# A change to a kernel

A Trainium2 kernel in Tile. Each change is traced through the code before it is run; then its result is given, and at the end why.

## The inputs

From the reference program:

~~~python
D_MODEL = 1024
BATCH = 1
SEQ = 256
DEPTH = 2
CHUNK = 64
Q_BLOCK = 128
PLE_DIM = 256
D_FF = 2816
CONV_DIM = 512
CONV_GROUPS = 8
CONV_K = 3
N_HEADS = 8
NOPE_DIM = 128
ROPE_DIM = 64
V_DIM = 128
Q_LORA = 384
KV_LORA = 256
ROPE_THETA = 10000.0
EPS = 1e-6
QK_DIM = NOPE_DIM + ROPE_DIM
ATTN_SCALE = QK_DIM ** -0.5
IN_SPLITS = (CONV_DIM, CONV_DIM, CONV_DIM, Q_LORA, KV_LORA, ROPE_DIM, D_MODEL, D_MODEL)
IN_COLS = sum(IN_SPLITS)
GLA_HEADS = 4
GLA_DK = D_MODEL // 2 // GLA_HEADS
GLA_DV = D_MODEL // GLA_HEADS
GLA_GATE_RANK = 16
GLA_TAU = 16.0
GLA_CHUNK = 64
NSA_HEADS = 16
NSA_GROUPS = 4
NSA_HPG = NSA_HEADS // NSA_GROUPS
NSA_HEAD_DIM = D_MODEL // NSA_HEADS
CMP_BLOCK = 32
CMP_STRIDE = 16
CMP_HIDDEN = 256
SLC_BLOCK = 64
SLC_TOP_N = 16
WINDOW = 512
ROPE_THETA_2 = 500000.0
ROT_DIM = NSA_HEAD_DIM // 4
N_EXPERTS = 16
N_EXPERT_GROUPS = 4
EXPERTS_PER_GROUP = N_EXPERTS // N_EXPERT_GROUPS
TOP_K = 2
D_FF_EXPERT = D_MODEL // 4
DN_ALPHA = (2 * DEPTH) ** 0.25
def setup_inputs(seed=0):
    out = dict(first_inputs(seed))
    for name, value in second_inputs(seed + 1).items():
        if name != "x":
            out[name + "_2"] = value
    return out
def setup_inputs(seed=0):
    import zlib
    import numpy as np
    out = dict(_drawn_inputs(seed))
    spreads = {}
    factors = {'nsa_cmp_pe_2': 2.721}
    for name, (base, spread) in spreads.items():
        noise = np.random.default_rng([zlib.crc32(name.encode()), seed]).standard_normal(out[name].shape)
        drawn = base * np.exp(spread * noise) if base else spread * noise
        out[name] = __import__('jax').numpy.asarray(drawn.astype(out[name].dtype))
    for name, factor in factors.items():
        out[name] = (out[name] * factor).astype(out[name].dtype)
    return out
~~~

## The kernel

This version passes the check below. Parts that the changes do not touch are left out, as marked.

~~~python
import math
from contextlib import ExitStack
import numpy as np
import concourse.bass as bass
import concourse.tile as tile
from concourse import mybir
from concourse._compat import with_exitstack
F32 = mybir.dt.float32
F32R = mybir.dt.float32r
I32 = mybir.dt.int32
AF = mybir.ActivationFunctionType
ALU = mybir.AluOpType
AX = mybir.AxisListType
P = 128
S = 256
D = 1024
DFF = 2816
NEG = -1e30
EPS = 1e-6
LN_EPS = 1e-5
ATTN_SCALE = 192 ** -0.5
# ... lines 22 to 27 stand in the diff
    cols, at = [], {}
    def put(name, a):
        a = np.asarray(a, np.float32).reshape(a.shape[0], -1)
        full = np.zeros((P, a.shape[1]), np.float32)
        full[:a.shape[0]] = a
        at[name] = (sum(c.shape[1] for c in cols), a.shape[1])
        cols.append(full)
    i = np.arange(P)
    put("ident", np.eye(P))
# ... lines 37 to 46 left out
    same = i[None, :] // 64 == i[:, None] // 64
# ... lines 48 to 52 left out
    inv2 = np.power(f32(500000.0), -np.arange(8, dtype=f32) * f32(2.0 / 16)).astype(f32)
    def tab(pos):
        ang = pos.astype(f32)[..., None] * inv2
        return np.cos(ang).astype(f32), np.sin(ang).astype(f32)
    c, s = tab(i[:, None] + P * np.arange(2)[None, :])
    put("nsa_cos", c)
    put("nsa_sin", s)
    c, s = tab(np.tile(np.arange(16) * 16 + 31, 4))
    put("cmp_cos", c)
# ... lines 62 to 67 stand in the diff
    _CONST["at"] = at
    return _CONST["arr"], _CONST["at"]
def dram(ap, offset, dims):
    return bass.AP(tensor=ap.tensor, offset=ap.offset + offset, ap=[list(d) for d in dims])
class Piece:
    def __init__(self, hi, lo, kk, cols):
        self.hi, self.lo, self.kk, self.cols = hi, lo, kk, cols
class Stream:
# ... lines 76 to 80 left out
    def add(self, key, kk, cols, parts, split=True):
        assert kk * cols <= WP, (key, kk, cols)
        self.specs.append((key, kk, cols, parts, split))
    def _load(self):
        key, kk, cols, parts, split = self.specs[self.ld]
        raw = self.raw_pool.tile([P, WP], F32, name="raw", tag="raw")
        for c0, width, src in parts:
            dst = raw[:, :kk * cols].rearrange("p (k c) -> p k c", k=kk)[:, :, c0:c0 + width]
# ... lines 89 to 91 left out
    def _split(self):
        key, kk, cols, parts, split = self.specs[self.sp]
        raw = self.raws.pop(self.sp)
        n = kk * cols
        if split:
            hi = self.hi_pool.tile([P, WP], F32R, name="hi", tag="hi")
            self.nc.scalar.activation(hi[:, :n], raw[:, :n], AF.Copy)
            lo = self.lo_pool.tile([P, WP], F32R, name="lo", tag="lo")
# ... lines 100 to 117 left out
class Rows:
# ... lines 119 to 123 left out
    def hi(self, k):
        p, j = self.idx[k]
        return p.hi[:, j, :]
    def lo(self, k):
        p, j = self.idx[k]
        return p.lo[:, j, :]
@with_exitstack
def kernel_body(ctx: ExitStack, tc: tile.TileContext, a, out, at, dbg=None):
# ... lines 132 to 139 left out
    nat = pool("nat", 2)
    gains = pool("gains", 2)
    work = pool("work", 2)
    def phase(name):
        return tc.tile_pool(name=name, bufs=2, reuse_waits="tile")
    sm = pool("sm", 6)
    psum = pool("psum", 2, space=bass.MemoryType.PSUM)
    def ps(tag, shape=(P, 512)):
        return psum.tile(list(shape), F32, name="ps_" + tag, tag=tag, bufs={"acc": 4, "mm": 2, "tp": 2}[tag])
    def b8(shape, dt=F32, name="b8"):
        return big.tile(shape, dt, name=name, tag="b8")
    def small(n, dt=F32, p=P):
        return sm.tile([p, n], dt, name=f"sm{n}", tag=f"sm{n}")
    st = Stream(nc, raw_pool, hi_pool, lo_pool, 11, 7)
    ncols = a["consts"].shape[1]
    const = cpool.tile([P, ncols], F32, name="const")
    def C(name):
        o, n = at[name]
        return const[:, o:o + n]
    ident = C("ident")
    mhalf = cpool.tile([P, 8], F32, name="mhalf")
    nc.vector.memset(mhalf, -0.5)
    ones = cpool.tile([1, P], F32, name="ones")
    nc.vector.memset(ones, 1.0)
# ... lines 164 to 166 left out
    def plan_cols(key, w, rows, c0, cols, kk=2):
        ld = w.shape[-1]
        nk = rows // P
        k = 0
        while k < nk:
# ... lines 172 to 185 stand in the diff
                                        [[2 * DFF, P], [P * 2 * DFF, 2], [1, 256]])) for j in range(2)]
        def dn(c, k):
            return [(0, D, dram(w_down, (c * 256 + k * P) * D, [[D, P], [P * D, 1], [1, D]]))]
        return gu, dn
    def moe_weights(wg, wu, wd):
        def gu(e, k):
            return [(256 * j, 256, dram(w, e * D * 256 + k * P * 256, [[256, P], [P * 256, 2], [1, 256]]))
                    for j, w in enumerate((wg, wu))]
        def dn(e, k):
            return [(0, D, dram(wd, e * 256 * D + k * P * D, [[D, P], [P * D, 1], [1, D]]))]
        return gu, dn
# ... lines 197 to 220 left out
    for n in range(2):
        plan_cols(f"gv{n}", w, D, 1024 + n * 512, 512)
    plan_cols("gr0", w, D, 2048, 528, 1)
    plan_cols("gq", w, D, 0, 512)
    plan_cols("gk", w, D, 512, 512)
    plan_cols("gr1", w, D, 2576, 512)
    for n in range(2):
# ... lines 228 to 234 stand in the diff
    plan_cols("nkw", w, D, 2048, 560, 1)
    plan_cols("nkc", w, D, 1024, 512)
    for n in range(2):
        plan_cols(f"nq{n}", w, D, n * 512, 512)
    for x in "kv":
        w1, w2 = a[f"nsa_w_cmp_{x}1_2"][0], a[f"nsa_w_cmp_{x}2_2"][0]
        for j in range(4):
            st.add("c1" + x, 4, 256, [(0, 256, dram(w1, j * 4 * P * 256, [[256, P], [P * 256, 4], [1, 256]]))], False)
        st.add("c2" + x, 2, 64, [(0, 64, dram(w2, 0, [[64, P], [P * 64, 2], [1, 64]]))], False)
# ... lines 244 to 246 left out
    def rows(key, n):
        return Rows([st.take(key) for _ in range(n)])
    def mm3(o, lh, ll, rh, rl, first, last):
        nc.tensor.matmul(o, lhsT=lh, rhs=rh, start=first, stop=False)
        nc.tensor.matmul(o, lhsT=lh, rhs=rl, start=False, stop=False)
        nc.tensor.matmul(o, lhsT=ll, rhs=rh, start=False, stop=last)
    def tok(x, k, t):
        return x[:, k, t * P:(t + 1) * P]
    def unit(o, xT, w, t, c0=0, cols=512):
# ... lines 256 to 259 left out
    def unit_T(o, xT, w, c0, ap=None):
        n = len(w)
        for k in range(n):
# ... lines 263 to 265 left out
            xh, xl = xT[0][:, k, :], xT[1][:, k, :]
# ... lines 267 to 269 left out
    def split_out(hi, lo, src):
        nc.scalar.activation(hi, src, AF.Copy)
        nc.vector.tensor_sub(lo, src, hi.bitcast(F32))
    def new_T(nk=8):
        return b8([P, nk, S], F32R, "xTh"), b8([P, nk, S], F32R, "xTl")
    def to_T(x, xT, t, k0, nk):
        for k in range(0, nk, 4):
            n = min(4, nk - k)
            p = ps("tp")
            for j in range(n):
                nc.tensor.transpose(p[:, j * P:(j + 1) * P], x[:, (k + j) * P:(k + j + 1) * P], ident)
            src = p[:, :n * P].rearrange("p (k c) -> p k c", k=n)
            split_out(xT[0][:, k0 + k:k0 + k + n, t * P:(t + 1) * P],
                      xT[1][:, k0 + k:k0 + k + n, t * P:(t + 1) * P], src)
    def bcast(src, n, tag="gain"):
# ... lines 285 to 295 left out
        nc.scalar.activation(y, x, AF.Square, accum_out=ss)
# ... lines 297 to 299 left out
        y = nat.tile([P, D], F32, name="hn", tag="hn")
        rms(h[:, t, :], gain, D, y)
        to_T(y, xT, t, 0, 8)
    def ffn(fp, key, xT, nch, finish, gate=None, after=None):
        acc = [[ps("acc") for n in range(2)] for t in range(2)]
        wgu, wdn, act, actT = {}, {}, {}, {}
        def gu(c, t):
            if t == 0:
                wgu[c] = rows(key + "gu", 4)
            p = ps("mm")
            unit(p, xT, wgu[c], t)
            sg = fp.tile([P, 256], F32, name="sg", tag="sg", bufs=3)
            nc.scalar.activation(sg, p[:, :256], AF.Silu)
            x = fp.tile([P, 256], F32, name="act", tag="act", bufs=3)
            if gate is None:
                nc.vector.tensor_mul(x, sg, p[:, 256:])
            else:
                nc.vector.scalar_tensor_tensor(x, p[:, 256:], gate(c, t), sg, op0=ALU.mult, op1=ALU.mult)
            act[c, t] = x
        def tr(c, t):
            if t == 0:
                actT[c] = (fp.tile([P, 2, S], F32R, name="aTh", tag="aTh"),
                           fp.tile([P, 2, S], F32R, name="aTl", tag="aTl"))
            to_T(act.pop((c, t)), actT[c], t, 0, 2)
        def down(c, t):
            if c not in wdn:
                wdn[c] = rows(key + "dn", 2)
            for n in range(2):
                for k in range(2):
                    mm3(acc[t][n], tok(actT[c][0], k, t), tok(actT[c][1], k, t),
                        wdn[c].hi(k)[:, n * 512:(n + 1) * 512], wdn[c].lo(k)[:, n * 512:(n + 1) * 512],
                        c == 0 and k == 0, c == nch - 1 and k == 1)
        units = [(c, t) for c in range(nch) for t in range(2)]
        for i, u in enumerate(units):
            gu(*u)
            if i >= 1:
                tr(*units[i - 1])
            if i == len(units) - 1:
                break
            if i >= 2:
                down(*units[i - 2])
        down(*units[-3]) if nch > 1 else None
        down(*units[-2])
        finish(0, acc[0])
        tr(*units[-1])
# ... lines 345 to 350 stand in the diff
    for t in range(2):
        nc.scalar.dma_start(h[:, t, :], dram(a["x"], t * P * D, [[D, P], [1, D]]))
    gain0 = bcast(a["ffn1_norm"][0], D)
    nc.scalar.dma_start(const, a["consts"])
    pos_i = res.tile([P, 2], I32, name="pos_i")
    nc.gpsimd.dma_start(pos_i, dram(a["positions"], 0, [[1, P], [P, 2]]))
    st.pump()
    xT = new_T()
# ... lines 359 to 372 left out
        for shift, dst in ((0.0, rope_s), (0.25, rope_c)):
# ... lines 374 to 389 left out
    p = ps("tp")
    nc.tensor.transpose(p[:, :24], cw_n, ident[:24, :24])
    nc.vector.tensor_copy(convw, p[:, :24])
    def rope(wp, dst, x, cos, sin, G, half):
# ... lines 394 to 401 left out
        nc.vector.tensor_add(dst[:, :, 1, :], A[:np_, :, 1, :], B[:np_, :, 0, :])
    def half_update(t, acc):
        for n in range(2):
            hh = h[:, t, n * 512:(n + 1) * 512]
            nc.vector.scalar_tensor_tensor(hh, acc[n], 0.5, hh, op0=ALU.mult, op1=ALU.add)
    def then_norm(gain, xT):
        def finish(t, acc):
            half_update(t, acc)
            norm_T(gain, t, xT)
# ... lines 411 to 416 stand in the diff
            qcT = (ma.tile([P, 3, S], F32R, name="qcTh", tag="qcTh", bufs=1),
                   ma.tile([P, 3, S], F32R, name="qcTl", tag="qcTl", bufs=1))
            kvT = (ma.tile([P, 2, S], F32R, name="kvTh", tag="kvTh", bufs=1),
                   ma.tile([P, 2, S], F32R, name="kvTl", tag="kvTl", bufs=1))
            krT = mp.tile([P, S], F32, name="krT", tag="krT", bufs=1)
            for t in range(2):
                p1, p2 = ps("acc"), ps("acc")
                unit(p1[:, :384], uT, w, t, 0, 384)
                unit(p2[:, :320], uT, w, t, 384, 320)
                y = nat.tile([P, D], F32, name="hn", tag="hn")
                rms(p1[:, :384], qg, 384, y[:, :384])
                to_T(y[:, :384], qcT, t, 0, 3)
                rms(p2[:, :256], kg, 256, y[:, 384:640])
                to_T(y[:, 384:640], kvT, t, 0, 2)
                kr = y[:, 640:768].rearrange("p (g c) -> p g c", g=2)
                nc.scalar.activation(kr, p2[:, None, 256:320].to_broadcast([P, 2, 64]), AF.Copy)
                kr4 = kr.rearrange("p g (x c) -> p g x c", x=2)
                rope(ma, kr4, kr4, rope_c[:, t, :], rope_s[:, t, :], 2, 32)
# ... lines 435 to 440 stand in the diff
            for m in range(0, 4, 2):
                p = ps("acc")
                for j in range(2):
                    unit_T(p[:, j * S:(j + 1) * S], uT, w, (m + j) * P)
                nc.scalar.activation(cT[:, m:m + 2, :], p.rearrange("p (m s) -> p m s", m=2), AF.Copy)
            w = rows(f"mB{i}2", 4)
            for m in range(0, 4, 2):
                p = ps("acc")
# ... lines 449 to 452 left out
            for m in range(4):
                cw = lambda j: convw[:, i * 12 + j * 4 + m:i * 12 + j * 4 + m + 1]
                nc.vector.tensor_scalar(y[:, m, :], z[:, m, :], cw(2), None, op0=ALU.mult)
                for j in (1, 0):
                    d = 2 - j
                    nc.vector.scalar_tensor_tensor(y[:, m, d:], z[:, m, :S - d], cw(j), y[:, m, d:],
                                                   op0=ALU.mult, op1=ALU.add)
            byT2 = b8([P, 2, 4, S], F32R, "byT")
            byT = (byT2[:, 0], byT2[:, 1])
            w = rows(f"mB{i}0", 4)
            for m in range(0, 4, 2):
                p = ps("acc")
                for j in range(2):
# ... lines 466 to 471 stand in the diff
                w = rows(f"uq{i}{hf}", 3)
                for t in range(2):
                    p = ps("mm")
                    for k in range(3):
                        sel = lambda x: x.rearrange("p (g c) -> p g c", g=4)[:, :, 128:192]
                        mm3(p[:, :256], tok(qcT[0], k, t), tok(qcT[1], k, t), sel(w.hi(k)), sel(w.lo(k)),
# ... lines 478 to 481 left out
                    pt = ps("tp")
# ... lines 483 to 487 left out
                    p = ps("mm")
# ... lines 489 to 494 left out
            for hf in range(2):
                w = rows(f"ukv{i}{hf}", 2)
                for m in range(0, 4, 2):
                    p = ps("mm")
# ... lines 499 to 501 left out
                for t in range(2):
                    p = ps("mm")
                    for k in range(2):
                        sel = lambda x: x.rearrange("p (g c) -> p g c", g=4)[:, :, 128:256]
# ... lines 506 to 511 stand in the diff
            wg = {}
            def gate_unit(j):
                n, t = divmod(j, 2)
                if t == 0:
                    wg[n] = rows(f"mG{i}{n}", 4)
                p = ps("acc")
                unit(p, uT, wg[n], t)
                sl = sig[n // 2][:, t, (n % 2) * 512:(n % 2 + 1) * 512]
                nc.scalar.activation(sl, p, AF.Tanh, scale=0.5)
                nc.vector.tensor_scalar(sl, sl, 0.5, 0.5, op0=ALU.mult, op1=ALU.add)
            probs = {}
            def scores(hd):
                b = 64 * (hd % 2)
                p = ps("mm")
                nm, sums = small(2), small(2)
                x = mb.tile([P, 384], F32, name="probs", tag="probs")
                for t in range(2):
                    ke = P * (t + 1)
                    sl = slice(0, P) if t == 0 else slice(P, 384)
# ... lines 531 to 536 left out
                for t in range(2):
                    sl = slice(0, P) if t == 0 else slice(P, 384)
                    nc.scalar.activation(x[:, sl], x[:, sl], AF.Exp, bias=nm[:, t:t + 1],
                                         accum_out=sums[:, t:t + 1])
                r = small(2)
                nc.vector.reciprocal(r, sums)
                for t in range(2):
                    sl = slice(0, P) if t == 0 else slice(P, 384)
                    nc.vector.tensor_scalar(x[:, sl], x[:, sl], r[:, t:t + 1], None, op0=ALU.mult)
                probs[hd] = x
            def mix(hd):
                x = probs.pop(hd)
                pt = ps("tp")
# ... lines 550 to 552 left out
                nc.scalar.activation(xT, pt[:, :384], AF.Copy)
                po = ps("acc")
                nc.tensor.matmul(po[:, :S], lhsT=v[:, 0, hd * P:(hd + 1) * P], rhs=xT[:, :256], start=True, stop=False)
                nc.tensor.matmul(po[:, P:S], lhsT=v[:, 1, hd * P:(hd + 1) * P], rhs=xT[:, 256:], start=False, stop=True)
                split_out(oT[0][:, hd, :], oT[1][:, hd, :], po[:, :S])
            scores(0)
            for hd in range(8):
                if hd < 7:
# ... lines 561 to 566 stand in the diff
                p = ps("acc")
                unit(p, byT, w, t)
                sl = sig[0][:, t, n * 512:(n + 1) * 512]
                nc.vector.tensor_mul(sl, sl, p)
        mT = new_T()
        for n in range(2):
            w = rows(f"mo{i}{n}", 4)
            for t in range(2):
                p = ps("acc")
# ... lines 576 to 579 left out
                nc.vector.tensor_add(s1, s1, s0)
                to_T(s1, mT, t, n * 4, 4)
        xT = new_T()
# ... lines 583 to 588 stand in the diff
                p = ps("acc")
                unit(p, xT, w, t)
                hh = h[:, t, n * 512:(n + 1) * 512]
                nc.vector.tensor_add(hh, hh, p)
# ... lines 593 to 598 stand in the diff
            for t in range(2):
                p = ps("acc")
                unit(p, pT, w, t)
                proj[n, t] = p
        for n in range(2):
            w = rows(f"pg{i}{n}", 4)
            for t in range(2):
                p = ps("mm")
# ... lines 607 to 610 left out
                hh = h[:, t, n * 512:(n + 1) * 512]
# ... lines 612 to 628 left out
                pn = nat.tile([P, D], F32, name="hn", tag="hn")[:, :256]
# ... lines 630 to 645 left out
                    y = nat.tile([P, D], F32, name="hn", tag="hn")
# ... lines 647 to 652 left out
    def layer_norm(t, acc, g, b, xT):
        y = nat.tile([P, D], F32, name="hn", tag="hn")
        stats = work.tile([P, 2, 6], F32, name="bst", tag="bst")
        for n in range(2):
            sl = slice(n * 512, (n + 1) * 512)
            nc.vector.scalar_tensor_tensor(y[:, sl], h[:, t, sl], ALPHA, acc[n], op0=ALU.mult, op1=ALU.add)
            nc.vector.bn_stats(stats[:, n, :], y[:, sl])
        ag = small(2)
        nc.vector.bn_aggr(ag, stats)
        v = small(1)
        nc.vector.tensor_scalar(v, ag[:, 1:2], LN_EPS, None, op0=ALU.add)
        r = small(1)
        nc.gpsimd.tensor_tensor(r, v, mhalf[:, :1], op=ALU.pow)
        for n in range(2):
            sl = slice(n * 512, (n + 1) * 512)
            nc.vector.scalar_tensor_tensor(y[:, sl], y[:, sl], ag[:, 0:1], g[:, sl], op0=ALU.subtract, op1=ALU.mult)
            nc.vector.scalar_tensor_tensor(h[:, t, sl], y[:, sl], r, b[:, sl], op0=ALU.mult, op1=ALU.add)
            if xT is not None:
                to_T(h[:, t, sl], xT, t, n * 4, 4)
# ... lines 672 to 677 stand in the diff
            acc = []
            for n in range(2):
                p = ps("acc")
# ... lines 681 to 691 stand in the diff
            s, bi = small(16), small(16)
# ... lines 693 to 703 stand in the diff
            top2 = small(1)
            nc.vector.tensor_reduce(top2, oh, axis=AX.X, op=ALU.max)
            nc.vector.tensor_scalar(oh, oh, top2, None, op0=ALU.is_equal)
            m, cand, sel = small(16), small(16), small(16)
            oh3 = oh[:, :, None].to_broadcast([P, 4, 4])
            m3 = m.rearrange("p (g e) -> p g e", g=4)
            pen = small(4)
            nc.vector.tensor_scalar(pen, oh, 1e30, -1e30, op0=ALU.mult, op1=ALU.add)
            nc.vector.tensor_mul(m3, b3, oh3)
            nc.vector.tensor_add(m3, m3, pen[:, :, None].to_broadcast([P, 4, 4]))
            for rnd in range(2):
                top, first = small(1), small(1)
                nc.vector.tensor_reduce(top, m, axis=AX.X, op=ALU.max)
                nc.vector.scalar_tensor_tensor(cand, m, top, C("first16"), op0=ALU.is_equal, op1=ALU.mult)
                nc.vector.tensor_reduce(first, cand, axis=AX.X, op=ALU.max)
                if rnd == 0:
                    nc.vector.tensor_scalar(sel, cand, first, None, op0=ALU.is_equal)
                    nc.vector.scalar_tensor_tensor(m, sel, -2e30, m, op0=ALU.mult, op1=ALU.add)
                else:
                    nc.vector.scalar_tensor_tensor(sel, cand, first, sel, op0=ALU.is_equal, op1=ALU.add)
            gt, tot, rt = small(16), small(1), small(1)
# ... lines 725 to 741 stand in the diff
        bup = gp.tile([1, 512], F32, name="bup", tag="bup", bufs=1)
        nc.gpsimd.dma_start(bup, dram(a["gla_b_gate_2"], 0, [[512, 1], [1, 512]]))
        ng = bcast(a["gla_norm_g_2"], 256)
        v = b8([P, 2, D], F32, "v")
        rs = b8([P, 2, D], F32, "rs")
        wv = [rows(f"gv{n}", 4) for n in range(2)]
        for t in range(2):
            for n in range(2):
                p = ps("acc")
                unit(p, xT, wv[n], t)
                nc.scalar.activation(v[:, t, n * 512:(n + 1) * 512], p, AF.Copy)
        def r_part(p, t, n):
            sl = rs[:, t, n * 512:(n + 1) * 512]
# ... lines 755 to 760 stand in the diff
        glT = gp.tile([16, S], F32, name="glT", tag="glT", bufs=1)
        nc.vector.tensor_copy(glT, p[:16, :S])
        la = b8([P, 2, 512], F32, "la")
        for t in range(2):
            p = ps("mm")
            nc.tensor.matmul(p, lhsT=glT[:, t * P:(t + 1) * P], rhs=wup, start=True, stop=False)
            nc.tensor.matmul(p, lhsT=ones, rhs=bup, start=False, stop=True)
            e = nat.tile([P, D], F32, name="hn", tag="hn")
            nc.scalar.activation(e[:, :512], p, AF.Abs)
            nc.scalar.activation(e[:, :512], e[:, :512], AF.Exp, scale=-1.0)
            nc.scalar.activation(e[:, :512], e[:, :512], AF.Ln, bias=1.0)
            nc.vector.scalar_tensor_tensor(la[:, t, :], p, 0.0, e[:, :512], op0=ALU.min, op1=ALU.subtract)
        for t in range(2):
# ... lines 774 to 779 stand in the diff
            for m in range(0, 4, 2):
                p = ps("acc")
                for x in range(2):
                    unit_T(p[:, x * S:(x + 1) * S], xT, w, (m + x) * P)
                nc.scalar.activation(qk[:, j, m:m + 2, :], p.rearrange("p (m s) -> p m s", m=2), AF.Copy,
                                     scale=128 ** -0.5 if j == 0 else 1.0)
        eb = b8([P, 2, 4, S], F32, "eb")
        kd = b8([P, 2, 4, S], F32, "kd")
        decay = gp.tile([P, 4, 4], F32, name="decay", tag="decay", bufs=1)
        kdn = gp.tile([P, 2, 4, P], F32, name="kdn", tag="kdn", bufs=1)
        for t in range(2):
            p = ps("mm")
# ... lines 792 to 799 left out
            last = gp.tile([P, 4, 2], F32, name="blast", tag="blast")
            nc.vector.tensor_copy(last, p4[:, :, :, 63])
            nc.scalar.activation(decay[:, :, 2 * t:2 * t + 2], last, AF.Exp)
            d4 = kd[:, 0, :, ts].rearrange("p h (c s) -> p h c s", c=2)
            nc.vector.tensor_sub(d4, last[:, :, :, None].to_broadcast([P, 4, 2, 64]), p4)
# ... lines 805 to 808 left out
            pt = ps("tp")
            for hd in range(4):
# ... lines 811 to 816 stand in the diff
        for t in range(2):
            p = ps("mm")
            ts = slice(t * P, (t + 1) * P)
# ... lines 820 to 824 left out
        for n in range(3):
# ... lines 826 to 828 left out
            for hp in range(2):
                p = ps("acc")
# ... lines 831 to 834 left out
                if n == 0:
                    nc.scalar.activation(cur[:, 2 * hp:2 * hp + 2, :], p.rearrange("p (h d) -> p h d", h=2), AF.Copy)
                else:
                    for x in range(2):
                        hd = 2 * hp + x
                        nc.vector.scalar_tensor_tensor(cur[:, hd, :], states[n][:, hd, :], decay[:, hd, n:n + 1],
                                                       p[:, x * 256:(x + 1) * 256], op0=ALU.mult, op1=ALU.add)
            states[n + 1] = cur
        w = rows("gr1", 4)
        for t in range(2):
# ... lines 845 to 850 stand in the diff
            y = nat.tile([P, D], F32, name="hn", tag="hn")
            for hp in range(2):
                p = ps("acc")
# ... lines 854 to 868 left out
            for hd in range(4):
                sl = slice(hd * 256, (hd + 1) * 256)
# ... lines 871 to 874 left out
    def nsa(np_, xT, yT):
# ... lines 876 to 879 left out
        pt = ps("tp")
# ... lines 881 to 885 left out
        for br, (key, npc) in enumerate((("nks", 4), ("nkw", 8))):
            w = rows(key, npc)
            for t in range(2):
                p = ps("acc")
# ... lines 890 to 896 left out
                pt = ps("tp")
                for g in range(4):
                    nc.tensor.transpose(pt[:, g * P:(g + 1) * P], kd[:, g].rearrange("p u d -> p (u d)"), ident)
                nc.scalar.activation(kT[:, br, :, t * P:(t + 1) * P], pt.rearrange("p (g c) -> p g c", g=4), AF.Copy)
                if br == 1:
                    p = ps("mm")
# ... lines 903 to 908 stand in the diff
            X[x] = b8([P, 16, 4, 16], F32, "X" + x)
            nc.vector.memset(X[x][:, :, :, 15:16], 0.0)
            x2[x] = nat.tile([P, D], F32, name="hn", tag="hn").rearrange("p (g s) -> p g s", g=4)
        for t in range(2):
            p = ps("acc")
            unit(p, xT, w, t)
            for j, x in enumerate("kv"):
                kd = np_.tile([P, 4, 2, 64], F32, name="kd", tag="kd")
                nc.scalar.activation(kd, p[:, j * 256:(j + 1) * 256].rearrange("p (g d) -> p g d", g=4)[:, :, None, :]
                                     .to_broadcast([P, 4, 2, 64]), AF.Copy)
                pt = ps("tp")
                for g in range(4):
                    nc.tensor.transpose(pt[:, g * P:(g + 1) * P], kd[:, g].rearrange("p u d -> p (u d)"), ident)
                p3 = pt.rearrange("p (g s) -> p g s", g=4)
                nc.scalar.activation(x2[x][:64, :, t * P:(t + 1) * P], p3[:64], AF.Copy)
                nc.vector.tensor_copy(x2[x][64:, :, max(t * P - 1, 0):(t + 1) * P - 1], p3[64:, :, 1 - t:])
        for x in "kv":
# ... lines 926 to 931 stand in the diff
            w = rows(f"nq{n}", 4)
            for t in range(2):
                p = ps("acc")
                unit(p, xT, w, t)
                q = qn_[:, t, n * 512:(n + 1) * 512]
                nc.scalar.activation(q, p, AF.Copy, scale=0.125)
                q8 = q.rearrange("p (h d) -> p h d", h=8)[:, :, 0:16].rearrange("p g (x c) -> p g x c", x=2)
                rope(np_, q8, q8, cos[:, t, :], sin[:, t, :], 8, 8)
                pt = ps("tp")
# ... lines 941 to 946 stand in the diff
        h1T = hv[:, 1, :512].rearrange("p (c g u b) -> p c g u b", c=2, g=4, u=4)
        for x in "kv":
            w1 = Rows([st.take("c1" + x) for _ in range(4)])
            p = ps("acc")
            for c in range(16):
                nc.tensor.matmul(p[:64, :256], lhsT=X[x][:, c].rearrange("p g b -> p (g b)"), rhs=w1.hi(c),
# ... lines 953 to 955 left out
            pt = ps("tp")
            for c in range(2):
                nc.tensor.transpose(pt[:, c * 64:(c + 1) * 64], h1[:, c * P:(c + 1) * P], ident[:64, :64])
            for c in range(2):
                src = pt[:, c * 64:(c + 1) * 64]
# ... lines 961 to 966 left out
            p = ps("acc")
            if x == "k":
# ... lines 969 to 974 left out
                pt = ps("tp")
                nc.tensor.transpose(pt[:, :64], kc.rearrange("p u d -> p (u d)"), ident[:64, :64])
                nc.vector.tensor_copy(kcT, pt[:, :64].rearrange("p (g b) -> p g b", g=4))
            else:
                for g in range(4):
                    for c in range(2):
                        nc.tensor.matmul(p[:64, g * 64:(g + 1) * 64],
                                         lhsT=h1T[:, c, g].rearrange("p u b -> p (u b)"),
                                         rhs=w2.hi(c), start=c == 0, stop=c == 1)
# ... lines 984 to 989 stand in the diff
            p3 = [ps("mm")[:, :P].rearrange("p (h b) -> p h b", h=8) for _ in range(2)]
            for hd in range(16):
# ... lines 992 to 994 left out
            x = np_.tile([P, 16, 16], F32, name="pc", tag="pc", bufs=1)
            mk = C("cmp_mask").rearrange("p (t b) -> p t b", t=2)[:, t, None, :].to_broadcast([P, 8, 16])
# ... lines 997 to 1000 left out
            nc.vector.tensor_sub(x, x, mx[:, :, None].to_broadcast([P, 16, 16]))
            nc.scalar.activation(x, x, AF.Exp)
            nc.vector.tensor_reduce(sums, x, axis=AX.X, op=ALU.add)
            nc.vector.reciprocal(wt, sums)
            nc.vector.scalar_tensor_tensor(wt, wt, C("cmp_any")[:, t:t + 1], g4[:, t, :, 0], op0=ALU.mult, op1=ALU.mult)
            nc.vector.tensor_mul(x, x, wt[:, :, None].to_broadcast([P, 16, 16]))
            pt = ps("tp")
            for g in range(4):
# ... lines 1009 to 1014 stand in the diff
        def scores(hd):
            b, g = 64 * (hd % 2), hd // 4
# ... lines 1017 to 1019 left out
            for t in range(2):
                ke = P * (t + 1)
                p = ps("mm")
# ... lines 1023 to 1030 left out
                for br in range(2):
                    nc.scalar.activation(x[:, br, :], x[:, br, :], AF.Exp, bias=nm[:, t, br:br + 1],
                                         accum_out=sums[:, t, br:br + 1])
# ... lines 1034 to 1042 left out
        def mix(hd):
            g, b = hd // 4, 64 * (hd % 2)
            if hd % 2 == 0:
                po[0] = ps("acc")
# ... lines 1047 to 1050 left out
            pt1, pt2 = ps("tp"), ps("tp")
# ... lines 1052 to 1064 left out
            if hd % 2 == 1:
                split_out(oT[0][:, hd // 2, :], oT[1][:, hd // 2, :], po[0][:, :S])
# ... lines 1067 to 1070 left out
            mix(hd)
        proj_ln("no", oT, 1, yT)
    yT = new_T()
# ... lines 1074 to 1087 stand in the diff
        'gla_norm_g_2', 'gla_w_out_2', 'nsa_w_in_2', 'nsa_w_cmp_k1_2', 'nsa_w_cmp_k2_2', 'nsa_w_cmp_v1_2',
        'nsa_w_cmp_v2_2', 'nsa_cmp_pe_2', 'nsa_w_out_2', 'moe_w_router_2', 'moe_b_router_2', 'moe_w_gate_2',
        'moe_w_up_2', 'moe_w_down_2', 'ln_g_2', 'ln_b_2']
# ... lines 1091 to 1094 left out
    consts, at = _constants()
# ... lines 1096 to 1106 left out
~~~

## The check

Each version is built for the chip and then run in the instruction-level simulator with its race detector on. The run must end, and the outputs must be finite and agree with the reference within bounds. A version can fail by a data race, a semaphore race, a deadlock, NaN or inf, wrong values, a read of memory that it has not written, or a refusal by the build. The simulator fills memory that was never written with NaN and refuses most reads of bytes that still belong to an earlier tile. Tile gives a tile its slot at its first write; tiles of one tag take their slots in the order in which the code first writes them, while other ready work may be reordered; a deadlock over slots is found when the kernel is built.

## Change 1, to the kernel above

~~~diff
--- before.py
+++ after.py
@@ -22,6 +22,7 @@
 ALPHA = 4 ** 0.25
 WP = 1024
 _CONST = {}
+MARK = lambda n: None
 def _constants():
     if _CONST:
         return _CONST["arr"], _CONST["at"]
@@ -62,6 +63,9 @@
     put("cmp_sin", s)
     r = np.arange(64)
     put("blockdiag", (r[:, None] // 16 == np.arange(4)[None, :]).astype(np.float32))
+    put("iota", np.broadcast_to(i.astype(np.float32), (P, P)))
+    put("before", (i[:, None] < i[None, :]).astype(np.float32))
+    put("ones", np.ones((P, P)))
     put("first4", np.broadcast_to(4.0 - np.arange(4), (P, 4)))
     put("first16", np.broadcast_to(16.0 - np.arange(16), (P, 16)))
     _CONST["arr"] = np.ascontiguousarray(np.concatenate(cols, 1))
@@ -172,14 +176,14 @@
             n = min(kk, nk - k)
             st.add(key, n, cols, [(0, cols, dram(w, k * P * ld + c0, [[ld, P], [P * ld, n], [1, cols]]))])
             k += n
-    def plan_ffn(key, gu, down, nch):
-        for c in range(nch + 1):
+    def plan_ffn(key, gu, down, nch, lag=1):
+        for c in range(nch + lag):
             if c < nch:
                 for k in range(0, 8, 2):
                     st.add(key + "gu", 2, 512, gu(c, k))
-            if c:
+            if c >= lag:
                 for k in range(2):
-                    st.add(key + "dn", 1, D, down(c - 1, k))
+                    st.add(key + "dn", 1, D, down(c - lag, k))
     def ffn_weights(w_gu, w_down):
         def gu(c, k):
             return [(256 * j, 256, dram(w_gu, k * P * 2 * DFF + j * DFF + c * 256,
@@ -228,7 +232,7 @@
         plan_cols(f"go{n}", a["gla_w_out_2"][0], D, n * 512, 512)
     def plan_moe(i):
         plan_cols(f"rt{i}", a["moe_w_router_2"], D, 0, 16, 8)
-        plan_ffn(f"me{i}", *moe_weights(a["moe_w_gate_2"][i], a["moe_w_up_2"][i], a["moe_w_down_2"][i]), 16)
+        plan_ffn(f"me{i}", *moe_weights(a["moe_w_gate_2"][i], a["moe_w_up_2"][i], a["moe_w_down_2"][i]), 16, 2)
     plan_moe(0)
     w = a["nsa_w_in_2"][0]
     plan_cols("nks", w, D, 1536, 512)
@@ -345,6 +349,7 @@
         down(*units[-1])
         finish(1, acc[1])
     def dump(name):
+        MARK("after " + name)
         if dbg is not None and name in dbg:
             for t in range(2):
                 nc.gpsimd.dma_start(dbg[name][t * P:(t + 1) * P, :], h[:, t, :])
@@ -411,6 +416,7 @@
         return finish
     def mixer(mp, i, uT, gain_next):
         with phase("mixa") as ma:
+            MARK("mA")
             qg = bcast(a["q_norm"][i], 384)
             kg = bcast(a["kv_norm"][i], 256)
             w = rows(f"mA{i}", 8)
@@ -435,6 +441,7 @@
                 pt = ps("tp")
                 nc.tensor.transpose(pt[:, :P], y[:, 640:768], ident)
                 nc.vector.tensor_copy(krT[:, t * P:(t + 1) * P], pt[:, :P])
+            MARK("mConv")
             cT = nat.tile([P, D], F32, name="hn", tag="hn").rearrange("p (m s) -> p m s", m=4)
             z = nat.tile([P, D], F32, name="hn", tag="hn").rearrange("p (m s) -> p m s", m=4)
             w = rows(f"mB{i}1", 4)
@@ -466,6 +473,7 @@
                     unit_T(p[:, j * S:(j + 1) * S], uT, w, (m + j) * P)
                 nc.vector.tensor_mul(y[:, m:m + 2, :], y[:, m:m + 2, :], p.rearrange("p (m s) -> p m s", m=2))
                 split_out(byT[0][:, m:m + 2, :], byT[1][:, m:m + 2, :], y[:, m:m + 2, :])
+            MARK("mUp")
             qn = b8([P, 8, S], F32, "qn")
             qrT = mp.tile([P, 4, S], F32, name="qrT", tag="qrT", bufs=1)
             for hf in range(2):
@@ -506,6 +514,7 @@
                         mm3(p, tok(kvT[0], k, t), tok(kvT[1], k, t), sel(w.hi(k)), sel(w.lo(k)), k == 0, k == 1)
                     nc.scalar.activation(v[:, t, hf * 512:(hf + 1) * 512], p, AF.Copy)
         with phase("mixb") as mb:
+            MARK("mAttn")
             sig = [b8([P, 2, D], F32, "sig") for _ in range(2)]
             oT = new_T()
             mask = C("mla_mask")
@@ -561,6 +570,7 @@
                     scores(hd + 1)
                 gate_unit(hd)
                 mix(hd)
+        MARK("mOut")
         for n in range(2):
             w = rows(f"co{i}{n}", 2)
             for t in range(2):
@@ -583,6 +593,7 @@
         out_proj(f"wo{i}", mT, lambda t: norm_T(gain_next, t, xT))
         return xT
     def out_proj(key, xT, then):
+        MARK("out_proj")
         for n in range(2):
             w = rows(f"{key}{n}", 4)
             for t in range(2):
@@ -593,6 +604,7 @@
                 if n == 1:
                     then(t)
     def ple(pp, i, xT, pT, then):
+        MARK("ple")
         proj = {}
         for n in range(2):
             w = rows(f"pp{i}{n}", 1)
@@ -672,6 +684,7 @@
     def ln_params(i, j):
         return bcast(a["ln_g_2"][i, j], D), bcast(a["ln_b_2"][i, j], D)
     def proj_ln(key, xT, i, yT):
+        MARK("proj_ln")
         g, b = ln_params(i, 0)
         ws = [rows(f"{key}{n}", 4) for n in range(2)]
         for t in range(2):
@@ -681,11 +694,11 @@
                 unit(p, xT, ws[n], t)
                 acc.append(p)
             layer_norm(t, acc, g, b, yT)
-    def moe(i, xT, yT):
+    def moe(fp, i, xT, last):
         rb = bcast(a["moe_b_router_2"], 16, "rb")
-        g, b = ln_params(i, 1)
+        g_ln, b_ln = ln_params(i, 1)
         w = rows(f"rt{i}", 1)
-        gates = {}
+        gates, hot = {}, {}
         def router(t):
             p = ps("mm")
             unit(p[:, :16], xT, w, t, 0, 16)
@@ -693,11 +706,13 @@
             nc.scalar.activation(s, p[:, :16], AF.Sigmoid)
             nc.vector.tensor_add(bi, s, rb)
             b3 = bi.rearrange("p (g e) -> p g e", g=4)
-            pr = work.tile([P, 4, 6], F32, name="pairs", tag="pairs")
+            pr = fp.tile([P, 4, 6], F32, name="pairs", tag="pairs")
             nc.vector.tensor_add(pr[:, :, 0:3], b3[:, :, 0:3], b3[:, :, 1:4])
             nc.vector.tensor_add(pr[:, :, 3:5], b3[:, :, 0:2], b3[:, :, 2:4])
             nc.vector.tensor_add(pr[:, :, 5:6], b3[:, :, 0:1], b3[:, :, 3:4])
-            gs, top, oh = small(4), small(1), small(4)
+            gs, top = small(4), small(1)
+            hg = fp.tile([P, 4], F32, name="hg", tag="hg", bufs=2)
+            oh = hg
             nc.vector.tensor_reduce(gs, pr, axis=AX.X, op=ALU.max)
             nc.vector.tensor_reduce(top, gs, axis=AX.X, op=ALU.max)
             nc.vector.scalar_tensor_tensor(oh, gs, top, C("first4"), op0=ALU.is_equal, op1=ALU.mult)
@@ -725,17 +740,180 @@
             nc.vector.tensor_mul(gt, s, sel)
             nc.vector.tensor_reduce(tot, gt, axis=AX.X, op=ALU.add)
             nc.vector.reciprocal(rt, tot)
-            gg = work.tile([P, 16], F32, name="gates", tag="gates", bufs=2)
+            gg = fp.tile([P, 16], F32, name="gates", tag="gates", bufs=2)
             nc.vector.tensor_scalar(gg, gt, rt, None, op0=ALU.mult)
-            gates[t] = gg
-        for t in range(2):
+            gates[t], hot[t] = gg, hg
+        xh, xl = b8([P, 2, D], F32R, "xh"), b8([P, 2, D], F32R, "xl")
+        OHs = b8([P, 2, 2 * 512], F32R, "OH")
+        OH = OHs[:, 0].rearrange("p (t g s) -> p t g s", t=2, g=4)
+        OHT = OHs[:, 1].rearrange("p (g s) -> p g s", g=4)
+        pos = fp.tile([P, 2], F32, name="pos", tag="pos", bufs=1)
+        for t in range(2):
+            split_out(xh[:, t], xl[:, t], h[:, t, :])
             router(t)
-        def finish(t, acc):
-            layer_norm(t, acc, g, b, yT)
-            if yT is None:
+            p = ps("mm")
+            nc.tensor.matmul(p[:, :4], lhsT=C("before"), rhs=hot[t], start=True, stop=t == 0)
+            if t:
+                nc.tensor.matmul(p[:, :4], lhsT=C("ones"), rhs=hot[0], start=False, stop=True)
+            junk = small(4)
+            nc.vector.scalar_tensor_tensor(junk, p[:, :4], 1.0, hot[t], op0=ALU.mult, op1=ALU.mult,
+                                           accum_out=pos[:, t:t + 1])
+            eq = fp.tile([P, P], F32, name="eq", tag="eq", bufs=1)
+            nc.vector.tensor_scalar(eq, C("iota"), pos[:, t:t + 1], None, op0=ALU.is_equal)
+            nc.vector.tensor_mul(OH[:, t], eq[:, None, :].to_broadcast([P, 4, P]),
+                                 hot[t][:, :, None].to_broadcast([P, 4, P]))
+        p = ps("mm")
+        for t in range(2):
+            nc.tensor.matmul(p[:, :4], lhsT=C("ones"), rhs=hot[t], start=t == 0, stop=t == 1)
+        over, top = fp.tile([P, 4], F32, name="over", tag="over", bufs=1), small(1)
+        nc.vector.tensor_reduce(top, p[:, :4], axis=AX.X, op=ALU.max)
+        nc.vector.tensor_scalar(over, p[:, :4], float(P), None, op0=ALU.is_gt)
+        count = fp.tile([1, 1], I32, name="count", tag="count", bufs=1)
+        nc.vector.tensor_copy(count, top[:1, :])
+        xg = [[b8([P, 4, 512], F32R, "xg") for _ in range(2)] for _ in range(2)]
+        for c in range(8):
+            for j, src in enumerate((xh, xl)):
+                p = ps("acc")
+                for t in range(2):
+                    nc.tensor.matmul(p, lhsT=src[:, t, c * P:(c + 1) * P], rhs=OH[:, t].rearrange("p g s -> p (g s)"),
+                                     start=t == 0, stop=t == 1)
+                dst = xg[c // 4][j][:, c % 4, :]
+                if j == 0:
+                    nc.scalar.activation(dst, p, AF.Copy)
+                else:
+                    nc.vector.tensor_copy(dst, p)
+        p = ps("mm")
+        for g in range(4):
+            for t in range(2):
+                nc.tensor.matmul(p[:, 4 * g:4 * g + 4], lhsT=OH[:, t, g, :].bitcast(F32),
+                                 rhs=gates[t][:, 4 * g:4 * g + 4], start=t == 0, stop=t == 1)
+        gslot = fp.tile([P, 16], F32, name="gslot", tag="gslot", bufs=1)
+        nc.vector.tensor_copy(gslot, p[:, :16])
+        for t in range(2):
+            pt = ps("tp")
+            for g in range(4):
+                nc.tensor.transpose(pt[:, g * P:(g + 1) * P], OH[:, t, g, :].bitcast(F32), ident)
+            nc.scalar.activation(OHT[:, :, t * P:(t + 1) * P], pt.rearrange("p (g s) -> p g s", g=4), AF.Copy)
+        wgu, wdn, act, actT, acc, ys = {}, {}, {}, {}, {}, {}
+        def gu(e):
+            wgu[e] = rows(f"me{i}gu", 4)
+            g = e // 4
+            p = ps("mm")
+            for k in range(8):
+                sl = lambda j: xg[k // 4][j][:, k % 4, g * P:(g + 1) * P]
+                mm3(p, sl(0), sl(1), wgu[e].hi(k), wgu[e].lo(k), k == 0, k == 7)
+            sg = fp.tile([P, 256], F32, name="sg", tag="sg", bufs=3)
+            nc.scalar.activation(sg, p[:, :256], AF.Silu)
+            x = fp.tile([P, 256], F32, name="act", tag="act", bufs=3)
+            nc.vector.scalar_tensor_tensor(x, p[:, 256:], gslot[:, e:e + 1], sg, op0=ALU.mult, op1=ALU.mult)
+            act[e] = x
+        def tr(e):
+            aT = (fp.tile([P, 2, P], F32R, name="aTh", tag="aTh"), fp.tile([P, 2, P], F32R, name="aTl", tag="aTl"))
+            to_T(act.pop(e), aT, 0, 0, 2)
+            actT[e] = aT
+        def down(e):
+            wd = rows(f"me{i}dn", 2)
+            g = e // 4
+            if e % 4 == 0:
+                acc[g] = [ps("acc") for _ in range(2)]
+            aT = actT.pop(e)
+            for n in range(2):
+                for k in range(2):
+                    mm3(acc[g][n], aT[0][:, k, :], aT[1][:, k, :], wd.hi(k)[:, n * 512:(n + 1) * 512],
+                        wd.lo(k)[:, n * 512:(n + 1) * 512], e % 4 == 0 and k == 0, e % 4 == 3 and k == 1)
+            if e % 4 == 3:
+                ys[g] = b8([P, 2, D], F32R, "ys")
+                for n in range(2):
+                    sl = slice(n * 512, (n + 1) * 512)
+                    split_out(ys[g][:, 0, sl], ys[g][:, 1, sl], acc[g][n])
+        def overflow():
+            oh = fp.tile([P, 2, P], F32, name="ohv", tag="ohv", bufs=1)
+            for t in range(2):
+                ov, ps_ = small(1), small(1)
+                junk = small(4)
+                nc.vector.scalar_tensor_tensor(junk, over, 1.0, hot[t], op0=ALU.mult, op1=ALU.mult, accum_out=ov)
+                nc.vector.tensor_scalar(ps_, pos[:, t:t + 1], -float(P), None, op0=ALU.add)
+                nc.vector.tensor_scalar(oh[:, t], C("iota"), ps_, ov, op0=ALU.is_equal, op1=ALU.mult)
+            xv = nat.tile([P, D], F32, name="hn", tag="hn")
+            for c in range(8):
+                p = ps("tp")
+                for t in range(2):
+                    nc.tensor.matmul(p[:, :P], lhsT=h[:, t, c * P:(c + 1) * P], rhs=oh[:, t], start=t == 0, stop=t == 1)
+                nc.vector.tensor_copy(xv[:, c * P:(c + 1) * P], p[:, :P])
+            p = ps("tp")
+            for t in range(2):
+                nc.tensor.matmul(p[:, :16], lhsT=oh[:, t], rhs=gates[t], start=t == 0, stop=t == 1)
+            gv = fp.tile([P, 16], F32, name="gv", tag="gv", bufs=1)
+            nc.vector.tensor_copy(gv, p[:, :16])
+            accv = [ps("acc") for _ in range(2)]
+            gu_w, dn_w = moe_weights(a["moe_w_gate_2"][i], a["moe_w_up_2"][i], a["moe_w_down_2"][i])
+            for e in range(16):
+                p = ps("mm")
+                for k in range(0, 8, 2):
+                    wv = fp.tile([P, 2, 512], F32, name="wv", tag="wv", bufs=1)
+                    for c0, width, src in gu_w(e, k):
+                        nc.gpsimd.dma_start(wv[:, :, c0:c0 + width], src)
+                    for j in range(2):
+                        nc.tensor.matmul(p, lhsT=xv[:, (k + j) * P:(k + j + 1) * P], rhs=wv[:, j, :],
+                                         start=k + j == 0, stop=k + j == 7)
+                sg = fp.tile([P, 256], F32, name="sg", tag="sg", bufs=3)
+                nc.scalar.activation(sg, p[:, :256], AF.Silu)
+                x = fp.tile([P, 256], F32, name="act", tag="act", bufs=3)
+                nc.vector.scalar_tensor_tensor(x, p[:, 256:], gv[:, e:e + 1], sg, op0=ALU.mult, op1=ALU.mult)
+                pt = ps("tp")
+                for k in range(2):
+                    nc.tensor.transpose(pt[:, k * P:(k + 1) * P], x[:, k * P:(k + 1) * P], ident)
+                xt = fp.tile([P, 256], F32, name="sg", tag="sg", bufs=3)
+                nc.vector.tensor_copy(xt, pt[:, :256])
+                for k in range(2):
+                    wv = fp.tile([P, 2, 512], F32, name="wv", tag="wv", bufs=1)
+                    for c0, width, src in dn_w(e, k):
+                        nc.gpsimd.dma_start(wv.rearrange("p n c -> p (n c)")[:, None, :], src)
+                    for n in range(2):
+                        nc.tensor.matmul(accv[n], lhsT=xt[:, k * P:(k + 1) * P], rhs=wv[:, n, :],
+                                         start=e == 0 and k == 0, stop=e == 15 and k == 1)
+            yv = nat.tile([P, D], F32, name="hn", tag="hn")
+            for n in range(2):
+                nc.vector.tensor_copy(yv[:, n * 512:(n + 1) * 512], accv[n])
+            for t in range(2):
+                pt = ps("tp")
+                nc.tensor.transpose(pt[:, :P], oh[:, t], ident)
+                ot = fp.tile([P, 256], F32, name="sg", tag="sg", bufs=3)
+                nc.vector.tensor_copy(ot[:, :P], pt[:, :P])
+                for n in range(2):
+                    p = ps("mm")
+                    nc.tensor.matmul(p, lhsT=ot[:, :P], rhs=yv[:, n * 512:(n + 1) * 512], start=True, stop=True)
+                    hh = h[:, t, n * 512:(n + 1) * 512]
+                    nc.vector.scalar_tensor_tensor(hh, p, 1.0 / ALPHA, hh, op0=ALU.mult, op1=ALU.add)
+        E = mybir.EngineType
+        for e in range(16):
+            gu(e)
+            if e >= 1:
+                tr(e - 1)
+            if e >= 2:
+                down(e - 2)
+            if e == 4:
+                n_top = nc.values_load(count[0:1, 0:1], engines=(E.Pool, E.Activation, E.PE, E.DVE))
+                with tc.If(n_top > P):
+                    overflow()
+        tr(15)
+        down(14)
+        down(15)
+        yT = None if last else new_T()
+        for t in range(2):
+            out_acc = []
+            for n in range(2):
+                p = ps("acc")
+                for g in range(4):
+                    for j in range(2):
+                        nc.tensor.matmul(p, lhsT=OHT[:, g, t * P:(t + 1) * P],
+                                         rhs=ys[g][:, j, n * 512:(n + 1) * 512],
+                                         start=g == 0 and j == 0, stop=g == 3 and j == 1)
+                out_acc.append(p)
+            layer_norm(t, out_acc, g_ln, b_ln, yT)
+            if last:
                 nc.sync.dma_start(dram(out, t * P * D, [[D, P], [1, D]]), h[:, t, :])
-        with phase("moe") as fp:
-            ffn(fp, f"me{i}", xT, 16, finish, gate=lambda e, t: gates[t][:, e:e + 1])
+        return yT
     def gla(gp, xT, yT):
         wup = gp.tile([16, 512], F32, name="wup", tag="wup", bufs=1)
         nc.gpsimd.dma_start(wup, dram(a["gla_w_gate_up_2"], 0, [[512, 16], [1, 512]]))
@@ -755,6 +933,7 @@
             nc.scalar.activation(sl, p, AF.Silu)
             s3 = sl.rearrange("p (h d) -> p h d", h=2)
             nc.vector.tensor_mul(s3, s3, ng[:, None, :].to_broadcast([P, 2, 256]))
+        MARK("gla_gate")
         w = rows("gr0", 8)
         p = ps("mm")
         unit_T(p[:, :S], xT, w, 0)
@@ -774,6 +953,7 @@
             p = ps("acc")
             unit(p, xT, w, t, 16, 512)
             r_part(p, t, 0)
+        MARK("gla_qk")
         qk = b8([P, 2, 4, S], F32, "qkT")
         for j, key in enumerate(("gq", "gk")):
             w = rows(key, 4)
@@ -811,6 +991,7 @@
                 nc.tensor.transpose(pt[:, hd * P:(hd + 1) * P], kd[:, 0, hd, ts], ident)
             nc.vector.tensor_copy(kdn[:, t], pt.rearrange("p (h s) -> p h s", h=4))
         qd, kneg = eb[:, 0], kd[:, 1]
+        MARK("gla_attn")
         sT = b8([P, 2, 4, P], F32, "sT")
         nc.vector.memset(sT, 0.0)
         tri = C("gla_tri").bitcast(I32)[:, None, :].to_broadcast([P, 4, P])
@@ -845,6 +1026,7 @@
             p = ps("acc")
             unit(p, xT, w, t, 0, 512)
             r_part(p, t, 1)
+        MARK("gla_o")
         oT = new_T()
         for t in range(2):
             po, ss = [], small(4)
@@ -903,6 +1085,7 @@
                     unit(p[:, :48], xT, w, t, 512, 48)
                     nc.scalar.activation(gt[:, t, :], p[:, :48], AF.Tanh, scale=0.5)
                     nc.vector.tensor_scalar(gt[:, t, :], gt[:, t, :], 0.5, 0.5, op0=ALU.mult, op1=ALU.add)
+        MARK("nsa_kc")
         w = rows("nkc", 4)
         X, x2 = {}, {}
         for x in "kv":
@@ -926,6 +1109,7 @@
             for c in range(16):
                 nc.vector.tensor_scalar(X[x][:, c, :, :15], x2[x][:, :, 2 * c:2 * c + 225:16], pe[:, c:c + 1], None,
                                         op0=ALU.add)
+        MARK("nsa_q")
         qn_ = b8([P, 2, D], F32, "q")
         qT = b8([P, 8, S], F32, "qT")
         for n in range(2):
@@ -941,6 +1125,7 @@
                 for j in range(4):
                     nc.tensor.transpose(pt[:, j * P:(j + 1) * P], q[:, j * P:(j + 1) * P], ident)
                 nc.vector.tensor_copy(qT[:, n * 4:n * 4 + 4, t * P:(t + 1) * P], pt.rearrange("p (g c) -> p g c", g=4))
+        MARK("nsa_cmp")
         kcT = np_.tile([P, 4, 16], F32, name="kcT", tag="kcT", bufs=1)
         hv = b8([P, 2, 1024], F32, "hv")
         vblk = hv[:64, 0].rearrange("p (g h d) -> p g h d", g=4, h=4)
@@ -984,6 +1169,7 @@
                 nc.vector.tensor_mul(
                     vblk, p[:64, :256].rearrange("p (g d) -> p g d", g=4)[:, :, None, :].to_broadcast([64, 4, 4, 64]),
                     C("blockdiag")[:64, None, :, None].to_broadcast([64, 4, 4, 64]))
+        MARK("nsa_cb")
         g4 = gt.rearrange("p t (h b) -> p t h b", b=3)
         pcT = b8([64, 4, S], F32, "pcT")
         for t in range(2):
@@ -1009,6 +1195,7 @@
                 nc.tensor.transpose(pt[:64, g * P:(g + 1) * P], x[:, 4 * g:4 * g + 4, :].rearrange("p h b -> p (h b)"),
                                     ident)
             nc.vector.tensor_copy(pcT[:, :, t * P:(t + 1) * P], pt[:64].rearrange("p (g c) -> p g c", g=4))
+        MARK("nsa_attn")
         oT = new_T()
         mask = C("nsa_mask")
         probs = {}
@@ -1074,14 +1261,15 @@
     with phase("gla") as gp:
         gla(gp, xT, yT)
     dump("gla")
-    xT = new_T()
-    moe(0, yT, xT)
+    with phase("moe0") as fp:
+        xT = moe(fp, 0, yT, False)
     dump("moe0")
     yT = new_T()
     with phase("nsa") as np_:
         nsa(np_, xT, yT)
     dump("nsa")
-    moe(1, yT, None)
+    with phase("moe1") as fp:
+        moe(fp, 1, yT, True)
 _INS = ['x', 'p', 'positions', 'ffn1_norm', 'ffn1_w_gu', 'ffn1_w_down', 'mix_norm', 'w_in', 'conv_w', 'w_conv_out',
         'q_norm', 'kv_norm', 'w_uq', 'w_ukv', 'w_mla_out', 'w_o', 'ffn2_norm', 'ffn2_w_gu', 'ffn2_w_down',
         'ple_norm', 'w_ple_gate', 'w_ple_proj', 'final_norm', 'gla_w_in_2', 'gla_w_gate_up_2', 'gla_b_gate_2',
~~~

### Trace

1. Hunks in order.
- `MARK = lambda n: None`, plus `MARK(...)` calls throughout.
- Constants `iota`, `before`, `ones`: three [128,128] blocks, 1536 B more per partition.
- `plan_ffn` gains `lag`; `plan_moe` passes 2.
- `moe` takes `fp`; `pairs` and `gates` move to `fp`; `oh` becomes the `hg` tile, tag bufs 2.
- New dispatch: b8 tiles `xh`, `xl`, `OHs`, four `xg`, four `ys`; PSUM tags mm, acc, tp.
- Expert loop `gu`/`tr`/`down` over 128 slots per group; `overflow()` under `tc.If`; a combine, then `layer_norm`.
- The driver opens phases `moe0` and `moe1`; `moe` returns its own `new_T()`.

2. `MARK` returns None and emits nothing, so its hunks close. `put("ones", ...)` is a key in `at`, separate from the Python tile `ones` of shape [1,P]. `put` takes [128,128] arrays; `ncols = a["consts"].shape[1]` follows the array's width, and the existing DMA fills all of `const`.

3. Does the weight queue match the consumer? With nch=16, lag=2, c runs 0..17: gu0, gu1, gu2 dn0, ..., gu15 dn13, dn14, dn15. The code runs `gu(0)`, `gu(1)`, `gu(2)` then `down(0)`; at e=15 `gu(15)`, `down(13)`; then `down(14)`, `down(15)`. Each gu takes 4 pieces, each down 2. The orders agree. For the default lag=1, `c >= lag` equals the old `if c`. `overflow` takes nothing from `st`, so it cannot shift the queue.

4. Router. `oh` is first `(gs == top) * first4`, then compared with its maximum, giving exactly one 1 per token. Both `hg` tiles are needed until the overflow; two writes into bufs=2 fill two slots. `gates` is likewise 2 of 2. `small(4)` now holds `gs`, `pen`, `junk`, all short lived, in six slots.

5. Positions. `matmul(p[:, :4], lhsT=C("before"), rhs=hot[t], start=True, stop=t == 0)`: before[s,tok] is 1 for s<tok, so token tok receives the earlier members of each group. At t=1 the second matmul adds `ones` times `hot[0]` and closes the group. The multiply by `hot[t]` with `accum_out=pos[:, t:t + 1]` keeps the token's own group. It has one PSUM tensor input and one SBUF input, which satisfies the Trainium skill's PSUM rule of at most one PSUM tensor input per VectorE instruction. `pos` column t is written before `eq` reads it.

6. One-hot. `OHs[:, 0]` has 1024 elements, viewed as t=2, g=4, s=128; `OH[:, t]` is [128,4,128], and both broadcast operands have that shape. Position 128 or above matches no iota, so such a token has a zero row. All of OH is written; unused slots are 0, not unwritten.

7. Gather. For c=0, 4 and 7, `dst` is `xg[0][j][:,0]`, `xg[1][j][:,0]` and `xg[1][j][:,3]`: all four 4x512 tiles are filled. The matmul gives [features, 512], one bank of 2 KiB; acc has four. Both operands are F32R. Each output is one token's value times 1 plus zeros, so hi and lo parts survive.

8. `gslot` uses four groups in one bank. Does a later `start` spoil an earlier sum? The loop finishes t=0 and t=1 for g before g+1 starts. Per the Trainium skill's PSUM page, `first_mm` clears bits over the bank, not data; no earlier group continues afterwards, so the sums stand. OH and gates are both read as F32 here. The transposes write `pt[:, g*P:...]`, all 512 columns, and `OHT[:, :, t*P:...]` covers both token halves.

9. b8 slots. Each tile is 8 KiB ([P,8,S], [P,2,D], [P,2,1024], [P,4,512] alike). The pool's count is left out. Live at the first `xg`: xh, xl, OHs, xg; the input pair is last read by `router(1)`. At most 2+2+1+4=9 exist even without that release. At `ys[3]`, OHs + 4 xg + 4 ys = 9, after `gu(15)` has read xg for the last time. At the final `new_T`: OHs + 4 ys + 2 = 7. In the mixer, uT 2, byT 1, qn 1, v 1, sig 2 and oT 2 overlap, because `gate_unit` reads uT during the head loop: nine by the printed lines. A strict ring would matter to OHs, but slots come from those free, so a later tile can step past it. No cycle follows.

10. Expert loop. `gu(0)`: lhsT is `xg[...][:, k%4, 0:128]`, rhs [128,512], output [128 slots,512]; start at k=0, stop at k=7. For e=9, g=2 selects columns 256..383; for e=15, g=3. `tr` writes aT of [P,2,P] through `to_T(..., 0, 0, 2)`, whose slice 0:128 fits. At step e, aT(e-1) is written while aT(e-2) awaits `down(e-2)`: two slots. aT(15) follows `down(13)`. `act` holds at most two of three.

11. acc banks. `acc[0]` opens at `down(0)` and closes at `down(3)` (e=5). At the `If` (e=4, after `down(2)`) it is still open with two banks; `accv` takes the other two. Inside the block only mm and tp are used besides. The groups occupy separate banks, so `accv`'s starts do not clear acc[0]'s bits. `down(3)` at e=5 continues with `start` False and finishes. When `down(4)` opens acc[1], accv has been read into `yv`. The count holds.

12. `count` is `top[:1]`, the maximum group size, converted to I32: an integer up to 256, exact. It is written before `values_load`. The engines named are Pool, Activation, PE, DVE; the block issues gpsimd DMAs, PE, scalar and vector work, nothing on sync. Does a skipped branch lose increments that later waits expect? `tc.If` is scheduled as a discrete unit with Tile's own semaphores; no printed line adds a manual one. The Trainium skill does not say more.

13. Overflow arithmetic. Each of 256 tokens has one group, so only one group can exceed 128, and its excess is at most 128: `ps_` 0..127. Other groups give `ov`=0. `xv` is [feature, slot]; `gv` holds zeros for other groups' experts, so all 16 experts may run. DMA parts cover wv columns 0..255 and 256..511; the down part fills all 1024. `wv` bufs=1 merely serialises loads with matmuls. `xt` reuses tag sg after the old sg is read. `hn` holds xv, then yv: two. The final `p / ALPHA + h` becomes `ALPHA*h + p` in `layer_norm`, the right sum. `xh`, `xl` were taken before h changes, and `lhsT=h` reads precede that write.

14. Combine. OHT is [slot, token] for lhsT; `ys[g][:, j, n * 512:(n + 1) * 512]` is [slot, 512]; eight matmuls from start to stop. Are ys complete? `split_out` runs over n=0,1 for hi and lo. Overflowed tokens have zero OHT columns and carry only the branch's result. Token t uses two acc banks; four exist. `layer_norm` writes the new pair in four-row halves for both t, so the returned xT is full, before `nsa` reads it. The last call gets None and stores h.

15. Space. `fp` sums to about 16.0 KiB: sg 3072, act 3072, aTh and aTl 4096, wv 4096, ohv 1024, eq 512, the rest near 500. The old moe phase was about 14 KiB (sg and act 6144, aTh/aTl 8192). Phase pools are freed on exit, and gla prints wup 2048, bup 2048, kdn 4096, glT 1024. The total cannot be formed because the pool sizes are left out.

16. Weighing: no printed line yields unwritten data, a mixed bank, or a wrong index. The riskiest new access is acc[0] left open across the conditional; four acc banks against acc[0]+accv close it. Remaining risk lies in the conditional's builder treatment, the `accum_out` form and the unseen SBUF total. The forecast is a pass.

Verdict before the run: it passes the check (chance of passing: 75 in 100).

### Result

The version deadlocked.

~~~text
DeadlockException: Deadlock detected!
Tile gain_15926 (needed by I-15927, InstDMACopy from kernel.py::290) is waiting for a slot of tag 'gain1024' of pool 'gains' (bufs=2); all of that tag's slots are held by gain_11894, gain_11896.
Tile act_12635 (needed by I-12558, BassTileConditionalBlock from kernel.py::897) is waiting for a slot of tag 'act' (without tag= or offset=, a tile's tag is its name) of pool 'moe0' (bufs=3); only 1 of that tag's slots is held (by act_12518), but this control-flow block can't start until as many are free as its body uses.
Tile hi_13259 (needed by I-13260, InstActivation from kernel.py::102) is waiting for a slot of tag 'hi' (without tag= or offset=, a tile's tag is its name) of pool 'hip' (bufs=7); all of that tag's slots are held by hi_12448, hi_12466, hi_12473, hi_12480, hi_12536, hi_13245, hi_13252.
Tile raw_13263 (needed by I-13264, InstDMACopy from kernel.py::93) is waiting for a slot of tag 'raw' (without tag= or offset=, a tile's tag is its name) of pool 'rawp' (bufs=5); all of that tag's slots are held by raw_12527, raw_12534, raw_13243, raw_13249, raw_13256.
If the tiles on a line above must be live at the same time, raise bufs= for their tag or give some of them another tag.
  line 1291, in kernel: with tile.TileContext(nc) as tc:
~~~

## Trying a fix

The `act` line blocks a conditional: the pool `moe0` has three `act` slots, `act_12518` holds one, and the block I-12558 waits until as many are free as its body uses. In the loop, `gu(4)` writes `act[4]` before the `If`, and only `tr(4)`, at e == 5 and so behind the block, reads it. The body of `overflow()` writes sixteen `act` tiles, enough to claim all three slots, while two are free. Neither side can move. The `gain1024`, `hi` and `raw` lines likely show later work queued behind it. The change's shared tag inside `overflow()` set this off. The fix tried here keeps the body off `act`. Tag `sg` has no tile live across the block, since `gu(4)` finishes reading its own; putting `x` there needs no space and leaves the block where it is.

~~~diff
--- before.py
+++ after.py
@@ -859,5 +859,5 @@
                 sg = fp.tile([P, 256], F32, name="sg", tag="sg", bufs=3)
                 nc.scalar.activation(sg, p[:, :256], AF.Silu)
-                x = fp.tile([P, 256], F32, name="act", tag="act", bufs=3)
+                x = fp.tile([P, 256], F32, name="sg", tag="sg", bufs=3)
                 nc.vector.scalar_tensor_tensor(x, p[:, 256:], gv[:, e:e + 1], sg, op0=ALU.mult, op1=ALU.mult)
                 pt = ps("tp")
~~~

With `x` under `sg`, the body asks for no `act` slot. Its own order is `sg`, `x`, `xt`: three slots, each freed by the next step, so the sixteen rounds cannot block. Across the block `acc[0]` holds two of four `acc` banks and `accv` takes two; `mm`, `tp`, `hn` and the small tiles have nothing carried over. Space is unchanged. A second fault that the deadlock hid, in the conditional or the numbers, is the main risk. Chance of passing: 77 in 100.

The patched version passed the check.

The run confirms that taking `x` off tag "act" removes the deadlock and that the outputs hold; the patched version was not run on a chip. It shows nothing of the skipped or taken branch on its own. The patch cures the fault. Inside the block `sg`, `x` and `xt` of one expert now fill the three `sg` slots. Placing the `If` before the expert loop would also leave no `act` tile live across it.

## Why change 1 failed

The deciding rule comes from the message: a conditional block cannot start until as many slots of a tag are free as its body uses. Tile schedules the block as one discrete unit, and tiles of one tag take their slots in the order in which the code first writes them: `tr(4)` writes a `tp` tile that comes behind those of `overflow()`, so here this reader cannot go ahead of the block to release the slot. Before the change no conditional stood between the write and the read of an expert's activation: in `ffn`, `tr(*units[i - 1])` followed `gu(*u)` in plain unrolled code, and a wait for a slot ended once the transposes had read it.

On a chip. The build stops while the instructions are being ordered, so no program exists and nothing reaches a chip.

The trace in hindsight. Step 10 went wrong: "`act` holds at most two of three" counted the writes of `gu` alone, though `overflow()` writes the same tag in the middle of the loop. Step 12 said "`tc.If` is scheduled as a discrete unit" but asked about skipped increments, not about slots needed at entry. Step 11 did take the census of live tiles across the `If`, but for acc alone: two held, two for `accv`. Step 13 looked at the body's use of tags wv, sg and hn and passed over its "act" line.

The same census for act was open in the printed code: 1 held plus 3 wanted against 3. Step 16 left the conditional's builder treatment as a remaining risk but named `acc[0]` as the riskiest access. The patched version leaves acc as it was and passes, so the count in step 11 held.

To carry over. When a Tile conditional is placed in a kernel, list for every tag its body writes the tiles live across the `If` whose readers come after it. Slots held by tiles that the body does not use, plus the body's own slots, must fit `bufs`, since the block needs its slots before it starts.
